# A change to a kernel

A Trainium2 kernel in Tile. Each change is traced through the code before it is run; then its result is given, and at the end why.

## The inputs

From the reference program:

~~~python
D_MODEL = 1024
BATCH = 1
SEQ = 512
DEPTH = 2
D_MIX = D_MODEL
D_SGU = D_MIX // 2
SGU_GROUPS = 4
SGU_GROUP_DIM = D_SGU // SGU_GROUPS
CHUNK = 128
D_ATTN = D_MIX - D_SGU
N_HEADS = 4
HEAD_DIM = D_ATTN // N_HEADS // 2
V_HEAD_DIM = 2 * HEAD_DIM
ROT_DIM = HEAD_DIM // 4
ROPE_THETA = 500000.0
Q_BLOCK = 128
D_FF = 2816
CONV_WIDTH = 3
EPS = 1e-6
D_IN = 2 * D_SGU + 3 * D_ATTN
_first_inputs = first_inputs
_narrow_inputs = first_inputs
DEPTH_2 = 1
D_RNN = D_MODEL // 2
RNN_BLOCKS = 8
RNN_BLOCK = D_RNN // RNN_BLOCKS
CONV_WIDTH_2 = 4
LRU_C = 8.0
N_HEADS_2 = 8
HEAD_DIM_2 = 64
N_KV = 2
REP = N_HEADS_2 // N_KV
D_ATT = N_HEADS_2 * HEAD_DIM_2
CMP_LEN = 32
CMP_STRIDE = 16
CMP_HIDDEN = 256
SLC_BLOCK = 64
SLC_TOPK = 16
WINDOW = 512
Q_BLOCK_2 = 64
D_FF_2 = 4 * D_MODEL
NEG = -1e30
FORCED = 1e4
_drawn_inputs = setup_inputs
def setup_inputs(seed=0):
    out = dict(first_inputs(seed))
    for name, value in second_inputs(seed + 1).items():
        if name != "x":
            out[name + "_2"] = value
    return out
def setup_inputs(seed=0):
    import zlib
    import numpy as np
    out = dict(_drawn_inputs(seed))
    spreads = {}
    factors = {'ada_b_2': 4.934,
     'conv_b_2': 7.848,
     'lru_ba_2': 64.0,
     'lru_bx_2': 24.291,
     'cmp_pos_k_2': 8.0,
     'cmp_pos_v_2': 3.628,
     'norm_rnn_out_2': 4.921,
     'norm_att_out_2': 4.714,
     'post_norm_mix_2': 3.405,
     'pre_norm_mlp_2': 3.27,
     'post_norm_mlp_2': 3.619}
    for name, (base, spread) in spreads.items():
        noise = np.random.default_rng([zlib.crc32(name.encode()), seed]).standard_normal(out[name].shape)
        drawn = base * np.exp(spread * noise) if base else spread * noise
        out[name] = __import__('jax').numpy.asarray(drawn.astype(out[name].dtype))
    for name, factor in factors.items():
        out[name] = (out[name] * factor).astype(out[name].dtype)
    return out
~~~

## The kernel

This version passes the check below. Parts that the changes do not touch are left out, as marked.

~~~python
import concourse.bass as bass
import concourse.tile as tile
from concourse import mybir
import numpy as np
F32 = mybir.dt.float32
F32R = mybir.dt.float32r
I32 = mybir.dt.int32
AF = mybir.ActivationFunctionType
ALU = mybir.AluOpType
AX = mybir.AxisListType
PSUM = bass.MemoryType.PSUM
P = 128
S = 512
D = 1024
KD = D // P
NT = S // P
EPS = 1e-6
BIG = 1e30
DEPTH = 2
FF = 2816
NFF = FF // P
GROUPS = ((0, 8), (8, 16), (16, 22))
# ... lines 23 to 25 left out
NCMP = 31
SCALE = 0.125
LAM_INIT = [0.8 - 0.6 * float(np.exp(-0.3 * l)) for l in range(DEPTH)]
SLOPES = [float(np.float32(2.0 ** (-(h + 1)))) for h in range(HEADS2)]
OFFS = (0, 512, 896, 1152)
TRI = 1280
def _fm(w):
    k, m = w.shape
    return w.reshape(k // P, P, m // P, P).transpose(2, 1, 0, 3).reshape(m // P, P, (k // P) * P)
def _tm(w, step):
    k, n = w.shape
    return w.reshape(k // P // step, step, P, n).transpose(0, 2, 1, 3).reshape(k // P // step, P, step * n)
def _cols(v):
    return np.asarray(v).reshape(-1, P).T
# ... lines 40 to 118 left out
STEPS = "a0 k1 a1 k2 a2 k3 a3 v0 v1 b04 n0 u0 u1 u2 u3 s0 s1 s2 s3 y0 y1 y2 y3 y4 y5 y6 y7"
CUT = None
STEPS2 = "b0 q1 w0 b1 q2 w1 p0 h0 c0 h1 c1 x0 x1 h2 c2 l0 q3 x2 h3 c3 p1 l1 x3 g0 l2 h4 c4 g1 l3 h5 c5 g2 g3 h6 c6 o0 n0 h7 c7"
ONE_BANKS = (3, 2, 2, 1)
ONE = dict(X=16, V=8, QK=10, p=8, pt=4, rp=4, OT=4, vt=4, u=4)
_dbg = None
def program(tc, a, at, out):
    nc = tc.nc
    count = [0]
    def dbg(name, ap):
        if _dbg is not None:
            _dbg(nc, name, ap)
    def nm(s):
        count[0] += 1
        return f"{s}_{count[0]}"
    import contextlib
    with contextlib.ExitStack() as ctx:
        const = ctx.enter_context(tc.tile_pool(name="const", bufs=1))
        wp = ctx.enter_context(tc.tile_pool(name="weights", bufs=3))
        scope = {}
        def enter(stack, name, banks, **bufs):
            scope["pool"] = stack.enter_context(tc.tile_pool(name=name, bufs=1, reuse_waits="tile"))
            scope["bufs"] = bufs
            scope["ps"] = stack.enter_context(tc.tile_pool(name="ps_" + name, bufs=1, space=PSUM, reuse_waits="tile"))
            scope["banks"] = dict(zip(("mm", "sc", "tr", "o"), banks))
        def tl(shape, dt, tag, bufs=None):
            return scope["pool"].tile(shape, dt, tag=tag, name=nm(tag), bufs=bufs or scope["bufs"][tag])
        def bank(tag="mm"):
            return scope["ps"].tile([P, 512], F32, tag=tag, name=nm(tag), bufs=scope["banks"][tag])
        def t2(tag, dt=F32R):
            return tl([P, 512], dt, tag)
        def wide(tag, n=512):
            return tl([P, 528], F32, tag)[:, :n]
        def small(n, tag, bufs):
            return tl([P, 16], F32, tag, bufs)[:, :n]
        def sqt():
            return wp.tile([P, 512], F32, tag="sq", name=nm("sq"), bufs=2)
        def ctile(shape, name, dt=F32):
            return const.tile(shape, dt, name=name, tag=name)
        V, A, G, T = nc.vector, nc.scalar, nc.gpsimd, nc.tensor
        def tt(e, o, i0, i1, op):
            e.tensor_tensor(o, i0, i1, op=op)
        def stt(o, i0, s, i1, op0, op1, **kw):
            V.scalar_tensor_tensor(o, i0, s, i1, op0, op1, **kw)
        def gscale(o, i, s, plus=0.0):
            G.tensor_scalar(o, i, s, plus, op0=ALU.mult, op1=ALU.add)
        def fr(ap):
            return ap.bitcast(F32)
        h = ctile([P, KD, S], "h")
        vec = ctile([P, a["vec"].shape[1]], "vec")
        with tc.high_priority():
            nc.sync.dma_start(vec, a["vec"])
            nc.sync.dma_start(h[:, 0, :], a["x"][:, 0, :])
        def col(n, j=0, w=1):
            return vec[:, at[n] + j:at[n] + j + w]
        ident = ctile([P, P], "ident")
        ones = ctile([P, P], "ones")
        G.memset(ones, 1.0)
        G.affine_select(out=ident, in_=ones, pattern=[[1, P]], base=0, channel_multiplier=-1,
                        compare_op=ALU.is_equal, fill=0.0)
        eps = ctile([P, 1], "eps")
        G.memset(eps, EPS)
        AHEAD = 260
        def prep(src, n=1024):
            with tc.high_priority(offset=AHEAD):
                raw = wp.tile([P, 1024], F32, tag="raw", name=nm("raw"), bufs=3)
                nc.sync.dma_start(raw[:, :n], src)
                hi = wp.tile([P, 1024], F32R, tag="whi", name=nm("whi"), bufs=3)
                gscale(hi[:, :n], raw[:, :n], 1.0)
                lo = wp.tile([P, 1024], F32R, tag="wlo", name=nm("wlo"), bufs=3)
                tt(V, lo[:, :n], raw[:, :n], fr(hi[:, :n]), ALU.subtract)
            return hi, lo
        def mm3(o, sh, sl, mh, ml, first, last):
            T.matmul(o, sh, mh, start=first, stop=False)
            T.matmul(o, sh, ml, start=False, stop=False)
            T.matmul(o, sl, mh, start=False, stop=last)
        def fm_k(o, w, X, kk, k, nk):
            c = slice(kk * P, kk * P + P)
            mm3(o, w[0][:, c], w[1][:, c], X[k][0], X[k][1], k == 0, k == nk - 1)
        def fm_group(srcs, X, tags):
            ws = [prep(s) for s in srcs]
            os = [bank(t) for t in tags]
            for k in range(KD):
                for o, w in zip(os, ws):
                    fm_k(o, w, X, k, k, KD)
            return os
        def fm(src, X, tag="mm"):
            return fm_group([src], X, [tag])[0]
        def split_scaled(src, gcol, tag):
            hi, lo = t2(tag), t2(tag)
            A.activation(hi, src, AF.Copy, scale=gcol)
            stt(lo, src, gcol, fr(hi), ALU.mult, ALU.subtract)
            return hi, lo
        def split(src, tag):
            hi, lo = t2(tag), t2(tag)
            A.copy(hi, src)
            tt(V, lo, src, fr(hi), ALU.subtract)
            return hi, lo
        class Sums:
            def __init__(self, total, temp=sqt):
                self.temp = temp
                self.acc = wp.tile([P, 512], F32, tag="acc", name=nm("acc"), bufs=2)
                self.n, self.total = 0, total
            def add(self, src, scale=1.0):
                t = self.acc if self.n == 0 else self.temp()
                A.activation(t, src, AF.Square, scale=scale)
                self.n += 1
                if self.n == self.total:
                    self.last = t
                elif self.n > 1:
                    tt(G, self.acc, self.acc, t, ALU.add)
            def columns(self, o, c):
                for t in range(NT):
                    s = slice(t * P, t * P + P)
                    T.matmul(o[:, c + t:c + t + 1], self.acc[:, s], ones[:, 0:1], start=True, stop=False)
                    T.matmul(o[:, c + t:c + t + 1], self.last[:, s], ones[:, 0:1], start=False, stop=True)
        def rstd_col(o, src, n):
            A.activation(o, src, AF.Sqrt, bias=eps, scale=1.0 / n)
            V.reciprocal(o, o)
        def rstd_newton(o, src, n, tag):
            w = src.shape[-1]
            x, t, y = (small(w, tag, 6) for _ in range(3))
            V.tensor_scalar(x, src, 1.0 / n, EPS, op0=ALU.mult, op1=ALU.add)
            V.tensor_scalar(y.bitcast(I32), x.bitcast(I32), -0.5, 1597463007.0, op0=ALU.mult, op1=ALU.add)
            c = 1.0
            for _ in range(3):
                tt(V, t, y, y, ALU.mult)
                tt(V, t, t, x, ALU.mult)
                stt(y, t, 3.0 / (c * c), y, ALU.subtract, ALU.mult)
                c = -0.5 * c * c * c
            V.tensor_scalar(o, y, c, None, op0=ALU.mult)
        def spread(c, tag, d=None, e=V):
            d = sqt() if d is None else d
            for t in range(NT):
                e.tensor_scalar(d[:, t * P:t * P + P], ident, c[:, t:t + 1], 0.0, op0=ALU.mult, op1=ALU.add)
            o = bank(tag)
            T.matmul(o, ones, d, start=True, stop=True)
            return o
        def norm_row(sums, tag):
            o = bank(tag)
            sums.columns(o, 0)
            c = small(NT, "rc", 3)
            rstd_col(c, o[:, 0:NT], D)
            return c, spread(c, tag)
        def row():
            return tl([P, 512], F32, "R", 2)
        mod = ctile([P, 48], "mod")
        silu_c = ctile([P, KD], "silu_c")
        A.activation(silu_c, col("c", 0, KD), AF.Silu)
        def ada_steps():
            for p in range(12):
                acc = wide("rp")
                for k in range(KD):
                    raw = t2("vt", F32)
# ... lines 273 to 286 left out
        stack = contextlib.ExitStack()
# ... lines 288 to 290 left out
        G.affine_select(out=maskT[:, 384:512], in_=maskT[:, 384:512], pattern=[[-1, P]], base=0, channel_multiplier=1,
                        compare_op=ALU.is_ge, fill=BIG)
# ... lines 293 to 314 left out
        def rows(tag="p"):
            x, y, z = (wide(tag) for _ in range(3))
            return [y[:, 384:512], z[:, 0:256], y[:, 0:384], x]
        def stacked(dst, top, bottom):
            nc.sync.dma_start(fr(dst[0:64]), fr(top))
            nc.sync.dma_start(fr(dst[64:128]), fr(bottom))
        def softmax(qs, ks, half, bias, p, mn, Z, z0):
            r = slice(64 * half, 64 * half + 64)
            for i in (3, 2, 1, 0):
# ... lines 324 to 331 left out
        def transposed(p, j):
            o = bank("tr")
            n = 512 - P * j
            for i in range(j, NT):
                T.transpose(o[:, (i - j) * P:(i - j + 1) * P], p[i][:, j * P:j * P + P], ident)
            hi, lo = t2("pt")[:, :n], t2("pt")[:, :n]
            A.copy(hi, o[:, :n])
            tt(V, lo, o[:, :n], fr(hi), ALU.subtract)
            return hi, lo
        def mixer(l, X, sums, on_h):
            li = LAM_INIT[l]
            CR, SR = tl([P, 512], F32, "CR", 1), tl([P, 512], F32, "SR", 1)
# ... lines 344 to 362 left out
            def rope(o):
                raw, sh = wide("rp"), wide("rp")
                A.copy(raw, o)
                V.stream_shuffle(sh, raw, shuf)
                tt(V, raw, o, CR, ALU.mult)
                tt(G, sh, sh, SR, ALU.mult)
                tt(G, raw, raw, sh, ALU.add)
                return raw
            def q_of(o):
                r = rope(o)
                hi, lo = t2("rp"), t2("rp")
                A.activation(hi, r, AF.Copy, scale=-SCALE)
                stt(lo, r, -SCALE, fr(hi), ALU.mult, ALU.subtract)
                qs = [t2("QK"), t2("QK")]
                stacked(qs[0], hi[0:64], lo[0:64])
                stacked(qs[1], lo[64:128], hi[64:128])
                return qs
            def k_of(o):
                r = rope(o)
                hi, lo = t2("rp"), t2("QK")
                A.copy(hi, r)
                tt(V, lo, r, fr(hi), ALU.subtract)
                ks = [t2("QK"), t2("QK")]
                for m in range(2):
                    x = hi[64 * m:64 * m + 64]
                    stacked(ks[m], x, x)
                return [(k, lo) for k in ks]
            def qk(hd):
                return q_of(fm(a[f"w_q{l}"][hd], X)), k_of(fm(a[f"w_k{l}"][hd], X))
            OT, Y = [], [None] * 8
            SL = small(16, "SL", 1)
            def attend(hd, qs, ks):
                mn, Z, c = (small(8, "sa", 6) for _ in range(3))
                p1 = rows()
# ... lines 397 to 418 left out
            def subln(h0, h1):
                c = SL[:, 4 * h0:4 * h1]
                rstd_newton(c, c, P, "nw")
                for hd in range(h0, h1):
                    tt(V, OT[hd], OT[hd], spread(SL[:, 4 * hd:4 * hd + 4], "o", t2("pt", F32), G), ALU.mult)
# ... lines 424 to 426 left out
            R = row()
# ... lines 428 to 440 left out
            VA = []
# ... lines 442 to 446 left out
            VT = []
# ... lines 448 to 475 left out
            U = {}
            def gate_u(g):
                o = fm(a[f"w_u{l}"][g], X)
                U[g] = t2("u", F32)
                tt(V, U[g], o, R, ALU.mult)
                A.activation(U[g], U[g], AF.Gelu_apprx_tanh)
            def sgu(g):
                x = bank()
                d = slice(g * P, g * P + P)
                for c in range(NT):
                    T.matmul(x[:, c * P:c * P + P], VT[c][:, d], ws[:, d], start=True, stop=True)
                y = wide("rp")
                b = bs[:, d].unsqueeze(1).to_broadcast([P, 4, P])
                stt(y.rearrange("p (c q) -> p c q", c=4), x.rearrange("p (c q) -> p c q", c=4), col(f"sgu_norm{l}", g),
                    b, ALU.mult, ALU.add)
                tt(G, U[g], y, U[g], ALU.mult)
            QK = {0: qks}
# ... lines 493 to 516 left out
        HID = ["V"] * 4 + ["QK"] * 5 + ["OT"] * 2 + ["u"] * 2
        def ffn(l, X, sums, on_h):
            R = row()
            hid = {}
            def conv(o, j):
                t = wide("p", 514)
                G.memset(t[:, 0:2], 0.0)
                tt(V, t[:, 2:514], o, R, ALU.mult)
                y = wide("p")
                A.activation(y, t[:, 0:512], AF.Identity, bias=col(f"cb{l}", j), scale=col(f"cw{l}0", j))
                stt(y, t[:, 1:513], col(f"cw{l}1", j), y, ALU.mult, ALU.add)
                stt(y, t[:, 2:514], col(f"cw{l}2", j), y, ALU.mult, ALU.add)
                return y
            def finish(j, og, ov):
                g = conv(og, j)
                A.activation(g, g, AF.Silu)
                v = conv(ov, NFF + j)
                tt(G, g, g, v, ALU.mult)
                hid[j] = split(g, HID[j % len(HID)])
            def up(j, then=None):
                os = fm_group([a[f"w_{n}{l}"][j] for n in "gv"], X, [("mm", "sc", "tr")[j % 3]] * 2)
                if then:
                    then()
                finish(j, *os)
            def down(g0, g1, last):
                n = g1 - g0
                for m in range(KD):
                    w = prep(a[f"w_d{l}"][m][:, g0 * P:g1 * P], n * P)
                    o = bank(("mm", "sc", "tr")[m % 3])
                    for k in range(n):
                        c = slice(k * P, k * P + P)
                        mm3(o, w[0][:, c], w[1][:, c], hid[g0 + k][0], hid[g0 + k][1], k == 0, k == n - 1)
                    tt(V, h[:, m, :], o, h[:, m, :], ALU.add)
                    if last:
                        on_h(m)
            def stats():
                _, Rp = norm_row(sums, "o")
                A.copy(R, Rp)
            for j in range(22):
                up(j, stats if j == 0 else None)
                for _ in range(2 if j > 18 else 1 if j else 0):
                    next(ada_it, None)
                if j == 9:
                    down(*GROUPS[0], False)
                if j == 17:
                    down(*GROUPS[1], False)
            down(*GROUPS[2], True)
        class Next:
            def __init__(self, gain):
                self.gain, self.X, self.sums = gain, {}, Sums(KD)
            def __call__(self, m):
                self.X[m] = split_scaled(h[:, m, :], col(self.gain, m), "X")
                self.sums.add(h[:, m, :])
        nx = Next("attn_norm0")
        for m in range(KD):
            if m > 0:
                nc.sync.dma_start(h[:, m, :], a["x"][:, m, :])
            nx(m)
        fin = [None, None]
        def last(m):
            if m == 0:
                fin[0], fin[1] = Sums(KD), Sums(KD)
            fin[0].add(h[:, m, :])
            fin[1].add(h[:, m, :], col("final_norm", m))
        if CUT == "two":
            G.memset(mod, 0.1)
            for m in range(KD):
                last(m)
        for l in range(DEPTH if CUT != "two" else 0):
            n2 = Next(f"ffn_norm{l}")
            mixer(l, nx.X, nx.sums, n2)
            if CUT == "mixer":
                dump = n2.X[7][1]
                nc.sync.dma_start(out[:, 0, :], fr(dump))
                stack.close()
                return
            nx = Next(f"attn_norm{l + 1}") if l + 1 < DEPTH else None
            ffn(l, n2.X, n2.sums, nx or last)
        stack.close()
        dbg("h1", h)
        stack = contextlib.ExitStack()
        enter(stack, "two", (2, 2, 2, 2), X=16, K=6, qt=2, VV=4, QS=8, PC=2, ATT=4, RNN=4, XR=5, p=6, pt=4, lr=6, bi=1, cp=1)
        def modulated(T8, gains, shift, temp):
            X = []
            for k in range(KD):
                t = temp()
                stt(t, h[:, k, :], gains[:, k:k + 1], T8, ALU.mult, ALU.mult)
                hi, lo = t2("X"), t2("X")
                A.activation(hi, t, AF.Identity, bias=shift[:, k:k + 1])
                stt(lo, t, shift[:, k:k + 1], fr(hi), ALU.add, ALU.subtract)
                X.append((hi, lo))
            return X
        G1 = ctile([P, KD], "G1")
        stt(G1, mod[:, 8:16], 1.0, col("pre_norm_mix", 0, KD), ALU.add, ALU.mult)
        tt(V, G1, G1, col("final_norm", 0, KD), ALU.mult)
        o = bank("tr")
        fin[0].columns(o, 0)
        fin[1].columns(o, 4)
        c12 = ctile([P, 16], "c12")
        rstd_col(c12[:, 0:4], o[:, 0:4], D)
        tt(V, c12[:, 8:12], c12[:, 0:4], c12[:, 0:4], ALU.mult)
        tt(V, c12[:, 8:12], o[:, 4:8], c12[:, 8:12], ALU.mult)
        rstd_col(c12[:, 4:8], c12[:, 8:12], D)
        tt(V, c12[:, 12:16], c12[:, 0:4], c12[:, 4:8], ALU.mult)
        X = modulated(spread(c12[:, 12:16], "tr"), G1, mod[:, 0:8], lambda: wide("lr"))
        base = tl([P, 512], F32, "base", 1)
        G.iota(base, pattern=[[-1, 512]], base=384, channel_multiplier=1, allow_small_or_imprecise_dtypes=True)
        G.affine_select(out=base, in_=base, pattern=[[-1, 512]], base=384, channel_multiplier=1,
                        compare_op=ALU.is_ge, fill=256 * BIG)
        def distances(g):
            b = t2("cp", F32)
            G.iota(b, pattern=[[128, 4], [0, 4], [-16, 32]], base=-31, channel_multiplier=1,
                   allow_small_or_imprecise_dtypes=True)
            bv = b.rearrange("p (i h n) -> p i h n", i=4, h=4)
            for z in range(4):
                gscale(bv[:, :, z, :], bv[:, :, z, :], SLOPES[4 * g + z])
            G.affine_select(out=b, in_=b, pattern=[[128, 4], [0, 4], [-16, 32]], base=-31, channel_multiplier=1,
                            compare_op=ALU.is_ge, fill=BIG)
            return b
        valid = ctile([P, 1], "valid")
        G.affine_select(out=valid, in_=ones[:, 0:1], pattern=[[0, 1]], base=-31, channel_multiplier=1,
                        compare_op=ALU.is_ge, fill=0.0)
# ... lines 639 to 658 left out
        def gelu(x, t):
            A.activation(t, x, AF.Square)
            V.tensor_scalar(t, t, 0.044715, 1.0, op0=ALU.mult, op1=ALU.add)
            tt(V, t, t, x, ALU.mult)
            A.activation(t, t, AF.Tanh, scale=float(np.sqrt(2.0 / np.pi)))
            V.tensor_scalar(t, t, 0.5, 0.5, op0=ALU.mult, op1=ALU.add)
            tt(V, x, x, t, ALU.mult)
        def compress(n, xs):
# ... lines 667 to 702 left out
            for g in range(2):
                o = bank()
                for z in range(2):
                    m, c = slice((2 * z + g) * P, (2 * z + g) * P + P), slice(z * P, z * P + 64)
                    mm3(o[:, 0:64], hh[:, m], hl[:, m], w[0][:, c], w[1][:, c], z == 0, z == 1)
                v = tl([P, 128], F32R, "vc", 2)
                A.copy(v[:, 0:64], o[:, 0:64])
                tt(V, v[:, 64:128], o[:, 0:64], fr(v[:, 0:64]), ALU.subtract)
                vc.append(v)
            return vc
        def keys(src):
            o = fm(a[src][0], X)
            hi, lo = t2("qt"), t2("K")
            A.copy(hi, o)
            tt(V, lo, o, fr(hi), ALU.subtract)
            out = []
            for g in range(2):
                k = t2("K")
                x = hi[64 * g:64 * g + 64]
                stacked(k, x, x)
                out.append((k, lo))
            return out
        QS = {}
        def queries(m):
            o = fm(a["w_q2"][m], X)
            hi, lo = t2("qt"), t2("qt")
            A.activation(hi, o, AF.Copy, scale=-SCALE)
            stt(lo, o, -SCALE, fr(hi), ALU.mult, ALU.subtract)
            for z in range(2):
                q = t2("QS")
                x = [w[64 * z:64 * z + 64] for w in ((hi, lo) if m < 2 else (lo, hi))]
                stacked(q, *x)
                QS[2 * m + z] = q
        PC = {}
        def compressed(g, KC):
            o = bank("sc")
            for i in range(NT):
                for z in range(4):
                    c = (4 * i + z) * 32
# ... lines 742 to 761 left out
        ATT = [None] * 4
        asum = Sums(4, lambda: t2("pt", F32))
        OUT = {}
        def bias_of(hd):
            b = t2("bi", F32)
            gscale(b, base, SLOPES[hd])
            return b
        def unit(hd, b, bias, tag="p"):
            g = hd // 4
            mn, Z = (small(4, "sa", 8) for _ in range(2))
# ... lines 772 to 786 left out
        def combine(hd):
            g, z = hd // 4, hd % 4
            o = OUT.pop(hd)
            r = slice(32 * z, 32 * z + 32)
            T.matmul(o, CK[1][g][r, :], PC[g][0][r, :], start=False, stop=False)
            T.matmul(o, CK[1][g][r, :], PC[g][1][r, :], start=False, stop=True)
            if hd % 2 == 0:
                ATT[hd // 2] = t2("ATT", F32)
            t = t2("pt", F32)
            A.copy(t[0:64], o[64:128])
            s = 64 * (hd % 2)
            tt(V, ATT[hd // 2][s:s + 64], o[0:64], t[0:64], ALU.add)
            if hd % 2 == 1:
                asum.add(ATT[hd // 2])
        sp = tl([P, 32], F32, "sp", 1)
        lam = col("lru_lambda", 0, 4)
        y, x1, x2, ng = sp[:, 0:4], sp[:, 4:8], sp[:, 8:12], sp[:, 12:16]
        V.tensor_scalar(ng, lam, -1.0, None, op0=ALU.mult)
        tt(V, y, lam, ng, ALU.min)
        A.activation(y, y, AF.Exp)
        V.tensor_scalar(x1, y, 2.0, None, op0=ALU.add)
        V.reciprocal(x1, x1)
        tt(V, y, y, x1, ALU.mult)
        tt(V, x1, y, y, ALU.mult)
# ... lines 811 to 815 left out
        V.tensor_scalar(x2, x2, 2.0, None, op0=ALU.mult)
        stt(x2, ng, 0.0, x2, ALU.max, ALU.add)
        sp8, nsp8 = sp[:, 16:20], sp[:, 20:24]
        V.tensor_scalar(sp8, x2, 8.0, None, op0=ALU.mult)
        V.tensor_scalar(nsp8, x2, -8.0, None, op0=ALU.mult)
        RNN, XR = {}, {}
        rsum = Sums(4)
        sp4, nsp4 = sp[:, 24:28], sp[:, 28:32]
        V.tensor_scalar(sp4, sp8, 0.5, None, op0=ALU.mult)
# ... lines 825 to 828 left out
        def gate_rnn(m):
            o = fm(a["w_gr"][m], X)
            RNN[m] = t2("RNN", F32)
            A.copy(RNN[m], o)
        def lru_in(m):
            o = fm(a["w_xr"][m], X)
            t = wide("lr", 516)
            G.memset(t[:, 0:3], 0.0)
            A.copy(t[:, 3:515], o)
            y = t2("XR", F32)
            A.activation(y, t[:, 0:512], AF.Identity, bias=col("conv_b", m), scale=col("conv_w0", m))
            for j in range(1, 4):
                stt(y, t[:, j:j + 512], col(f"conv_w{j}", m), y, ALU.mult, ALU.add)
            XR[m] = y
        def lru_gates(m):
# ... lines 844 to 858 left out
            A.activation(gt[0], aa, AF.Square)
            stt(q, gt[0], 1.0, q, ALU.add, ALU.mult)
            stt(y, gt[1], 1.0, y, ALU.add, ALU.mult)
            A.activation(q, q, AF.Sqrt, scale=0.25)
            tt(G, y, y, q, ALU.mult)
            s = t2("XR", F32)
            V.tensor_tensor_scan(s, aa, y, 0.0, ALU.mult, ALU.add)
            XR[m] = s
        def lru_out():
            for m in range(4):
                A.activation(RNN[m], RNN[m], AF.Gelu_apprx_tanh)
            for m in range(4):
                tt(G, RNN[m], XR[m], RNN[m], ALU.mult)
                rsum.add(RNN[m])
        Y = [None] * 8
        def half_norm(sums, tiles, gain, k0):
            o = bank()
            sums.columns(o, 0)
            c = small(4, "rc", 3)
            rstd_newton(c, o[:, 0:4], 512, "nw")
            R = spread(c, "mm")
            for m in range(4):
                tt(V, tiles[m], tiles[m], R, ALU.mult)
                Y[k0 + m] = split_scaled(tiles[m], col(gain, m), "X")
        KS = [keys("w_ks")]
        queries(0)
        KS.append(keys("w_kw"))
        gates = ctile([P, NT, 24], "gates")
        VV = []
        os = [bank(t) for t in ("mm", "o", "mm", "o")]
        for c in range(4):
            w = prep(a["w_vv"][c], 560)
            for kk in range(2):
                k = 2 * c + kk
                n = slice(280 * kk, 280 * kk + 280)
                for t in range(NT):
                    tok = slice(t * P, t * P + P)
                    mm3(os[t][:, 0:280], X[k][0][:, tok], X[k][1][:, tok], w[0][:, n], w[1][:, n], k == 0, k == KD - 1)
# ... lines 897 to 904 left out
        V.tensor_scalar(gates, gates, 0.5, 0.5, op0=ALU.mult, op1=ALU.add)
        def head(hd):
            bias = bias_of(hd)
            unit(hd, 0, bias)
            unit(hd, 1, bias)
        CK = {}
        def do2(step):
# ... lines 912 to 930 left out
            elif c == "o":
                lru_out()
            elif c == "n":
                half_norm(rsum, RNN, "norm_rnn_out", 0)
        for step in STEPS2.split():
            do2(step)
        for m in range(4):
            dbg(f"rnn{m}", RNN[m])
            dbg(f"nsa{m}", ATT[m])
        half_norm(asum, ATT, "norm_att_out", 4)
        R1 = spread(c12[:, 0:4], "o")
        for k in range(KD):
            stt(h[:, k, :], h[:, k, :], col("final_norm", k), R1, ALU.mult, ALU.mult)
        ysum = Sums(KD)
        YO = []
        w = [[], []]
        for m0, tags in ((0, ("mm", "mm", "mm", "sc")), (4, ("mm", "sc", "mm", "mm"))):
            os = [bank(t) for t in tags]
            for z, n in enumerate("ra"):
                ws = [prep(a[f"w_o2{n}"][m0 // 2 + i]) for i in range(2)]
                for m in range(4):
                    for k in range(4):
                        c = slice((m % 2) * 512 + k * P, (m % 2) * 512 + k * P + P)
                        mm3(os[m], ws[m // 2][0][:, c], ws[m // 2][1][:, c], *Y[4 * z + k], z + k == 0, z + k == 4)
            for o in os:
                y = t2("QS", F32)
                A.copy(y, o)
                ysum.add(y)
                YO.append(y)
        gp = ctile([P, 3 * KD], "gp")
        stt(gp[:, 0:8], mod[:, 16:24], 1.0, col("post_norm_mix", 0, KD), ALU.add, ALU.mult)
        stt(gp[:, 8:16], mod[:, 40:48], 1.0, col("post_norm_mlp", 0, KD), ALU.add, ALU.mult)
        stt(gp[:, 16:24], mod[:, 32:40], 1.0, col("pre_norm_mlp", 0, KD), ALU.add, ALU.mult)
        def residual(ys, sums, g, each, temp):
            _, R = norm_row(sums, "tr")
            for m in range(KD):
                t = temp()
                stt(t, ys[m], g[:, m:m + 1], R, ALU.mult, ALU.mult)
                tt(V, h[:, m, :], h[:, m, :], t, ALU.add)
                each(m)
        xsum = Sums(KD)
        residual(YO, ysum, gp[:, 0:8], lambda m: xsum.add(h[:, m, :]), lambda: wide("lr"))
        dbg("x3", h)
        stack.close()
        stack = contextlib.ExitStack()
        enter(stack, "mlp", (3, 2, 2, 1), X=16, H=36, y2=8, t=6)
        _, T8 = norm_row(xsum, "tr")
        X = modulated(T8, gp[:, 16:24], mod[:, 24:32], lambda: t2("t", F32))
        hid = {}
        def ff1(j):
            o = fm(a["w_f1"][j], X, ("mm", "sc", "tr")[j % 3])
            r = t2("t", F32)
            A.activation(r, o, AF.Relu)
            q = t2("t", F32)
            tt(G, q, r, r, ALU.mult)
            hid[j] = split(q, "H")
        y2 = [t2("y2", F32) for _ in range(KD)]
        fsum = Sums(KD)
        def ff2(g0, g1):
            for m in range(KD):
                w = prep(a["w_f2"][m][:, g0 * P:g1 * P])
                o = bank(("mm", "sc", "tr")[m % 3])
                for k in range(8):
                    c = slice(k * P, k * P + P)
                    mm3(o, w[0][:, c], w[1][:, c], hid[g0 + k][0], hid[g0 + k][1], k == 0, k == 7)
                if g0 == 0:
                    A.copy(y2[m], o)
                else:
                    tt(V, y2[m], o, y2[m], ALU.add)
                if g1 == 32:
                    fsum.add(y2[m])
        if CUT == "two":
            for j in range(3):
                ff1(j)
            nc.sync.dma_start(out[:, 0, :], fr(hid[2][1]))
            stack.close()
            return
        for j in range(10):
            ff1(j)
        for g in range(4):
            ff2(8 * g, 8 * g + 8)
            for j in range(8 * g + 10, min(8 * g + 18, 32)):
                ff1(j)
        def store(m):
            nc.sync.dma_start(out[:, m, :], h[:, m, :])
        residual(y2, fsum, gp[:, 8:16], store, lambda: t2("t", F32))
        stack.close()
def kernel(**inputs):
    import concourse.bacc as _bacc
    from concourse.bass_utils import run_bass_kernel_spmd as _run
    arrays, at = _layout(inputs)
    nc = _bacc.Bacc("TRN2", target_bir_lowering=False, num_devices=1)
    a, ins = {}, {}
    for n, v in arrays.items():
        ins[f"in_{n}_dram"] = v
        a[n] = nc.dram_tensor(f"in_{n}_dram", v.shape, mybir.dt.from_np(v.dtype), kind="ExternalInput").ap()
    out = nc.dram_tensor("out_0_dram", (P, KD, S), F32, kind="ExternalOutput").ap()
    with tile.TileContext(nc, schedule_with_timeline_sim=True) as tc:
        program(tc, a, at, out)
    r = _run(nc, [ins], core_ids=[0])
    got = r.results[0]["out_0_dram"]
    return got.transpose(2, 1, 0).reshape(1, S, D)
~~~

## The check

Each version is built for the chip and then run in the instruction-level simulator with its race detector on. The run must end, and the outputs must be finite and agree with the reference within bounds. A version can fail by a data race, a semaphore race, a deadlock, NaN or inf, wrong values, a read of memory that it has not written, or a refusal by the build. The simulator fills memory that was never written with NaN and refuses most reads of bytes that still belong to an earlier tile. Tile gives a tile its slot at its first write; tiles of one tag take their slots in the order in which the code first writes them, while other ready work may be reordered; a deadlock over slots is found when the kernel is built.

## Change 1, to the kernel above

~~~diff
--- before.py
+++ after.py
@@ -179,6 +179,7 @@
         eps = ctile([P, 1], "eps")
         G.memset(eps, EPS)
         AHEAD = 260
+        HALVES = slice(0, 256), slice(256, 512)
         def prep(src, n=1024):
             with tc.high_priority(offset=AHEAD):
                 raw = wp.tile([P, 1024], F32, tag="raw", name=nm("raw"), bufs=3)
@@ -215,23 +216,30 @@
             tt(V, lo, src, fr(hi), ALU.subtract)
             return hi, lo
         class Sums:
-            def __init__(self, total, temp=sqt):
-                self.temp = temp
-                self.acc = wp.tile([P, 512], F32, tag="acc", name=nm("acc"), bufs=2)
-                self.n, self.total = 0, total
-            def add(self, src, scale=1.0):
-                t = self.acc if self.n == 0 else self.temp()
-                A.activation(t, src, AF.Square, scale=scale)
-                self.n += 1
-                if self.n == self.total:
-                    self.last = t
-                elif self.n > 1:
+            def __init__(self, total, temp=sqt, acc=None, extra=None, apart=1):
+                self.temp, self.extra, self.apart, self.total = temp, extra or temp, apart, total
+                self.acc = acc() if acc else wp.tile([P, 512], F32, tag="acc", name=nm("acc"), bufs=2)
+                self.n, self.halves, self.parts = 0, 0, [self.acc]
+            def add(self, write, ts=slice(0, 512)):
+                if ts.start == 0:
+                    self.n += 1
+                    apart = self.n > self.total - self.apart
+                    t = self.acc if self.n == 1 else (self.extra if apart else self.temp)()
+                    if apart:
+                        self.parts.append(t)
+                else:
+                    self.halves += 1
+                    t = self.parts[self.halves]
+                write(t[:, ts])
+                if 1 < self.n <= self.total - self.apart:
                     tt(G, self.acc, self.acc, t, ALU.add)
-            def columns(self, o, c):
-                for t in range(NT):
-                    s = slice(t * P, t * P + P)
-                    T.matmul(o[:, c + t:c + t + 1], self.acc[:, s], ones[:, 0:1], start=True, stop=False)
-                    T.matmul(o[:, c + t:c + t + 1], self.last[:, s], ones[:, 0:1], start=False, stop=True)
+            def square(self, src, scale=1.0, ts=slice(0, 512)):
+                self.add(lambda t: A.activation(t, src, AF.Square, scale=scale), ts)
+        def columns(o, groups, tiles=range(NT)):
+            todo = [(p, c + n, t) for i in range(max(len(q.parts) for q, _ in groups)) for q, c in groups
+                    for p in q.parts[i:i + 1] for n, t in enumerate(tiles)]
+            for i, (p, c, t) in enumerate(todo):
+                T.matmul(o[:, c:c + 1], p[:, t * P:t * P + P], ones[:, 0:1], start=i == 0, stop=i == len(todo) - 1)
         def rstd_col(o, src, n):
             A.activation(o, src, AF.Sqrt, bias=eps, scale=1.0 / n)
             V.reciprocal(o, o)
@@ -247,16 +255,17 @@
                 stt(y, t, 3.0 / (c * c), y, ALU.subtract, ALU.mult)
                 c = -0.5 * c * c * c
             V.tensor_scalar(o, y, c, None, op0=ALU.mult)
-        def spread(c, tag, d=None, e=V):
+        def spread(c, tag, d=None, e=V, o=None):
             d = sqt() if d is None else d
-            for t in range(NT):
+            n = c.shape[-1]
+            for t in range(n):
                 e.tensor_scalar(d[:, t * P:t * P + P], ident, c[:, t:t + 1], 0.0, op0=ALU.mult, op1=ALU.add)
-            o = bank(tag)
-            T.matmul(o, ones, d, start=True, stop=True)
+            o = bank(tag)[:, 0:n * P] if o is None else o
+            T.matmul(o, ones, d[:, 0:n * P], start=True, stop=True)
             return o
         def norm_row(sums, tag):
             o = bank(tag)
-            sums.columns(o, 0)
+            columns(o, [(sums, 0)])
             c = small(NT, "rc", 3)
             rstd_col(c, o[:, 0:NT], D)
             return c, spread(c, tag)
@@ -540,15 +549,22 @@
                 finish(j, *os)
             def down(g0, g1, last):
                 n = g1 - g0
-                for m in range(KD):
-                    w = prep(a[f"w_d{l}"][m][:, g0 * P:g1 * P], n * P)
-                    o = bank(("mm", "sc", "tr")[m % 3])
+                steps = [(m, slice(0, 512)) for m in range(KD)]
+                if last and l == DEPTH - 1:
+                    steps[6:] = [(m, ts) for ts in HALVES for m in (6, 7)]
+                ws, os = {}, {}
+                for m, ts in steps:
+                    if ts.start == 0:
+                        ws[m] = prep(a[f"w_d{l}"][m][:, g0 * P:g1 * P], n * P)
+                        os[m] = bank(("mm", "sc", "tr")[m % 3])
+                    w, o = ws[m], os[m]
                     for k in range(n):
                         c = slice(k * P, k * P + P)
-                        mm3(o, w[0][:, c], w[1][:, c], hid[g0 + k][0], hid[g0 + k][1], k == 0, k == n - 1)
-                    tt(V, h[:, m, :], o, h[:, m, :], ALU.add)
+                        mm3(o[:, ts], w[0][:, c], w[1][:, c], hid[g0 + k][0][:, ts], hid[g0 + k][1][:, ts],
+                            k == 0, k == n - 1)
+                    tt(V, h[:, m, ts], o[:, ts], h[:, m, ts], ALU.add)
                     if last:
-                        on_h(m)
+                        on_h(m, ts) if l == DEPTH - 1 else on_h(m)
             def stats():
                 _, Rp = norm_row(sums, "o")
                 A.copy(R, Rp)
@@ -566,18 +582,18 @@
                 self.gain, self.X, self.sums = gain, {}, Sums(KD)
             def __call__(self, m):
                 self.X[m] = split_scaled(h[:, m, :], col(self.gain, m), "X")
-                self.sums.add(h[:, m, :])
+                self.sums.square(h[:, m, :])
         nx = Next("attn_norm0")
         for m in range(KD):
             if m > 0:
                 nc.sync.dma_start(h[:, m, :], a["x"][:, m, :])
             nx(m)
         fin = [None, None]
-        def last(m):
+        def last(m, ts=slice(0, 512)):
             if m == 0:
-                fin[0], fin[1] = Sums(KD), Sums(KD)
-            fin[0].add(h[:, m, :])
-            fin[1].add(h[:, m, :], col("final_norm", m))
+                fin[0], fin[1] = (Sums(KD, apart=2, extra=lambda: t2("X", F32)) for _ in range(2))
+            fin[0].square(h[:, m, ts], ts=ts)
+            fin[1].square(h[:, m, ts], col("final_norm", m), ts=ts)
         if CUT == "two":
             G.memset(mod, 0.1)
             for m in range(KD):
@@ -596,29 +612,41 @@
         dbg("h1", h)
         stack = contextlib.ExitStack()
         enter(stack, "two", (2, 2, 2, 2), X=16, K=6, qt=2, VV=4, QS=8, PC=2, ATT=4, RNN=4, XR=5, p=6, pt=4, lr=6, bi=1, cp=1)
-        def modulated(T8, gains, shift, temp):
-            X = []
+        c12 = ctile([P, 24], "c12")
+        def modulated(X, ts, T8, gains, shift, temp):
             for k in range(KD):
-                t = temp()
-                stt(t, h[:, k, :], gains[:, k:k + 1], T8, ALU.mult, ALU.mult)
-                hi, lo = t2("X"), t2("X")
+                t = temp()[:, ts]
+                stt(t, h[:, k, ts], gains[:, k:k + 1], T8, ALU.mult, ALU.mult)
+                if ts.start == 0:
+                    X.append((t2("X"), t2("X")))
+                hi, lo = (w[:, ts] for w in X[k])
                 A.activation(hi, t, AF.Identity, bias=shift[:, k:k + 1])
                 stt(lo, t, shift[:, k:k + 1], fr(hi), ALU.add, ALU.subtract)
-                X.append((hi, lo))
-            return X
+        def rstd_half(o, v):
+            A.activation(o, v, AF.Sqrt, scale=1.0 / D)
+            V.reciprocal(o, o)
         G1 = ctile([P, KD], "G1")
         stt(G1, mod[:, 8:16], 1.0, col("pre_norm_mix", 0, KD), ALU.add, ALU.mult)
         tt(V, G1, G1, col("final_norm", 0, KD), ALU.mult)
-        o = bank("tr")
-        fin[0].columns(o, 0)
-        fin[1].columns(o, 4)
-        c12 = ctile([P, 16], "c12")
-        rstd_col(c12[:, 0:4], o[:, 0:4], D)
-        tt(V, c12[:, 8:12], c12[:, 0:4], c12[:, 0:4], ALU.mult)
-        tt(V, c12[:, 8:12], o[:, 4:8], c12[:, 8:12], ALU.mult)
-        rstd_col(c12[:, 4:8], c12[:, 8:12], D)
-        tt(V, c12[:, 12:16], c12[:, 0:4], c12[:, 4:8], ALU.mult)
-        X = modulated(spread(c12[:, 12:16], "tr"), G1, mod[:, 0:8], lambda: wide("lr"))
+        X = []
+        for z, ts in enumerate(HALVES):
+            o = bank("tr")
+            columns(o, [(fin[0], 0), (fin[1], 2)], (2 * z, 2 * z + 1))
+            s1, s2 = c12[:, 2 * z:2 * z + 2], c12[:, 4 + 2 * z:6 + 2 * z]
+            v, c = c12[:, 8 + 2 * z:10 + 2 * z], c12[:, 12 + 2 * z:14 + 2 * z]
+            V.tensor_scalar(v, o[:, 0:2], EPS, EPS * EPS * D, op0=ALU.mult, op1=ALU.add)
+            tt(V, v, o[:, 2:4], v, ALU.add)
+            rstd_half(c, v)
+            V.tensor_copy(s1, o[:, 0:2])
+            V.tensor_copy(s2, o[:, 2:4])
+            modulated(X, ts, spread(c, "o"), G1, mod[:, 0:8], lambda: wide("lr"))
+        rstd_col(c12[:, 0:4], c12[:, 0:4], D)
+        for _ in range(2):
+            tt(V, c12[:, 4:8], c12[:, 4:8], c12[:, 0:4], ALU.mult)
+        gp = ctile([P, 3 * KD], "gp")
+        stt(gp[:, 0:8], mod[:, 16:24], 1.0, col("post_norm_mix", 0, KD), ALU.add, ALU.mult)
+        stt(gp[:, 8:16], mod[:, 40:48], 1.0, col("post_norm_mlp", 0, KD), ALU.add, ALU.mult)
+        stt(gp[:, 16:24], mod[:, 32:40], 1.0, col("pre_norm_mlp", 0, KD), ALU.add, ALU.mult)
         base = tl([P, 512], F32, "base", 1)
         G.iota(base, pattern=[[-1, 512]], base=384, channel_multiplier=1, allow_small_or_imprecise_dtypes=True)
         G.affine_select(out=base, in_=base, pattern=[[-1, 512]], base=384, channel_multiplier=1,
@@ -710,8 +738,18 @@
                 tt(V, v[:, 64:128], o[:, 0:64], fr(v[:, 0:64]), ALU.subtract)
                 vc.append(v)
             return vc
+        first = {}
+        def project_first(names):
+            ws = [prep(src) for src in names.values()]
+            os = [bank(t) for t in ("mm", "mm", "sc")]
+            for ts in HALVES:
+                for k in range(KD):
+                    for o, w in zip(os, ws):
+                        c = slice(k * P, k * P + P)
+                        mm3(o[:, ts], w[0][:, c], w[1][:, c], X[k][0][:, ts], X[k][1][:, ts], k == 0, k == KD - 1)
+            first.update(zip(names, os))
         def keys(src):
-            o = fm(a[src][0], X)
+            o = first.pop(src)
             hi, lo = t2("qt"), t2("K")
             A.copy(hi, o)
             tt(V, lo, o, fr(hi), ALU.subtract)
@@ -724,7 +762,7 @@
             return out
         QS = {}
         def queries(m):
-            o = fm(a["w_q2"][m], X)
+            o = first.pop(m) if m in first else fm(a["w_q2"][m], X)
             hi, lo = t2("qt"), t2("qt")
             A.activation(hi, o, AF.Copy, scale=-SCALE)
             stt(lo, o, -SCALE, fr(hi), ALU.mult, ALU.subtract)
@@ -797,7 +835,7 @@
             s = 64 * (hd % 2)
             tt(V, ATT[hd // 2][s:s + 64], o[0:64], t[0:64], ALU.add)
             if hd % 2 == 1:
-                asum.add(ATT[hd // 2])
+                asum.square(ATT[hd // 2])
         sp = tl([P, 32], F32, "sp", 1)
         lam = col("lru_lambda", 0, 4)
         y, x1, x2, ng = sp[:, 0:4], sp[:, 4:8], sp[:, 8:12], sp[:, 12:16]
@@ -869,17 +907,18 @@
                 A.activation(RNN[m], RNN[m], AF.Gelu_apprx_tanh)
             for m in range(4):
                 tt(G, RNN[m], XR[m], RNN[m], ALU.mult)
-                rsum.add(RNN[m])
+                rsum.square(RNN[m])
         Y = [None] * 8
         def half_norm(sums, tiles, gain, k0):
             o = bank()
-            sums.columns(o, 0)
+            columns(o, [(sums, 0)])
             c = small(4, "rc", 3)
             rstd_newton(c, o[:, 0:4], 512, "nw")
             R = spread(c, "mm")
             for m in range(4):
                 tt(V, tiles[m], tiles[m], R, ALU.mult)
                 Y[k0 + m] = split_scaled(tiles[m], col(gain, m), "X")
+        project_first({"w_ks": a["w_ks"][0], 0: a["w_q2"][0], "w_kw": a["w_kw"][0]})
         KS = [keys("w_ks")]
         queries(0)
         KS.append(keys("w_kw"))
@@ -941,79 +980,124 @@
         R1 = spread(c12[:, 0:4], "o")
         for k in range(KD):
             stt(h[:, k, :], h[:, k, :], col("final_norm", k), R1, ALU.mult, ALU.mult)
-        ysum = Sums(KD)
-        YO = []
-        w = [[], []]
-        for m0, tags in ((0, ("mm", "mm", "mm", "sc")), (4, ("mm", "sc", "mm", "mm"))):
+        sums = [Sums(KD, apart=2, temp=lambda: t2("pt", F32), acc=lambda: wide("lr"), extra=lambda: wide("p"))
+                for _ in range(3)]
+        Z = [t2("QS", F32) for _ in range(KD)]
+        def y_out(o, m, ts):
+            g = gp[:, m:m + 1]
+            sums[0].square(o[:, ts], ts=ts)
+            sums[1].square(o[:, ts], g, ts=ts)
+            sums[2].add(lambda t: stt(t, o[:, ts], g, h[:, m, ts], ALU.mult, ALU.mult), ts)
+            A.activation(Z[m][:, ts], o[:, ts], AF.Copy, scale=g)
+        full = slice(0, 512)
+        for ms, tags in (((0, 1, 2, 3), ("mm", "mm", "sc", "sc")), ((4, 5), ("mm", "mm")), ((6, 7), ("sc", "sc"))):
             os = [bank(t) for t in tags]
-            for z, n in enumerate("ra"):
-                ws = [prep(a[f"w_o2{n}"][m0 // 2 + i]) for i in range(2)]
-                for m in range(4):
-                    for k in range(4):
-                        c = slice((m % 2) * 512 + k * P, (m % 2) * 512 + k * P + P)
-                        mm3(os[m], ws[m // 2][0][:, c], ws[m // 2][1][:, c], *Y[4 * z + k], z + k == 0, z + k == 4)
-            for o in os:
-                y = t2("QS", F32)
-                A.copy(y, o)
-                ysum.add(y)
-                YO.append(y)
-        gp = ctile([P, 3 * KD], "gp")
-        stt(gp[:, 0:8], mod[:, 16:24], 1.0, col("post_norm_mix", 0, KD), ALU.add, ALU.mult)
-        stt(gp[:, 8:16], mod[:, 40:48], 1.0, col("post_norm_mlp", 0, KD), ALU.add, ALU.mult)
-        stt(gp[:, 16:24], mod[:, 32:40], 1.0, col("pre_norm_mlp", 0, KD), ALU.add, ALU.mult)
-        def residual(ys, sums, g, each, temp):
-            _, R = norm_row(sums, "tr")
-            for m in range(KD):
-                t = temp()
-                stt(t, ys[m], g[:, m:m + 1], R, ALU.mult, ALU.mult)
-                tt(V, h[:, m, :], h[:, m, :], t, ALU.add)
-                each(m)
-        xsum = Sums(KD)
-        residual(YO, ysum, gp[:, 0:8], lambda m: xsum.add(h[:, m, :]), lambda: wide("lr"))
+            ws = {}
+            halved = ms[0] == 6
+            if not halved:
+                todo = [(n, m, full) for n in range(2) for m in ms]
+            else:
+                todo = [(n, m, ts) for ts in HALVES for n in range(2) for m in ms]
+            for n, m, ts in todo:
+                if m % 2 == 0 and ts.start == 0:
+                    ws[n, m // 2] = prep(a["w_o2" + "ra"[n]][m // 2])
+                w = ws[n, m // 2]
+                for k in range(4):
+                    c = slice((m % 2) * 512 + k * P, (m % 2) * 512 + k * P + P)
+                    y = [q[:, ts] for q in Y[4 * n + k]]
+                    mm3(os[m - ms[0]][:, ts], w[0][:, c], w[1][:, c], *y, n + k == 0, n + k == 4)
+                if n == 1 and halved:
+                    y_out(os[m - ms[0]], m, ts)
+            if not halved:
+                for o, m in zip(os, ms):
+                    y_out(o, m, full)
+        Rs = []
+        cy = tl([P, 16], F32, "cy", 1)
+        for z, ts in enumerate(HALVES):
+            o = bank("tr")
+            columns(o, list(zip(sums, (0, 2, 4))), (2 * z, 2 * z + 1))
+            q = 8 * z
+            r, u, v, c = (cy[:, q + 2 * i:q + 2 * i + 2] for i in range(4))
+            A.activation(r, o[:, 0:2], AF.Sqrt, bias=eps, scale=1.0 / D)
+            V.reciprocal(r, r)
+            tt(V, u, o[:, 2:4], r, ALU.mult)
+            stt(u, o[:, 4:6], 2.0, u, ALU.mult, ALU.add)
+            tt(V, u, u, r, ALU.mult)
+            tt(V, v, u, c12[:, 4 + 2 * z:6 + 2 * z], ALU.add)
+            rstd_col(c, v, D)
+            b = bank("o")
+            spread(r, None, o=b[:, 0:256])
+            spread(c, None, o=b[:, 256:512])
+            Rs.append(b)
+        X = []
+        for z, ts in enumerate(HALVES):
+            for k in range(KD):
+                if z == 0:
+                    X.append((t2("X"), t2("X")))
+                t = wide("lr")[:, ts]
+                tt(V, t, Z[k][:, ts], Rs[z][:, 0:256], ALU.mult)
+                tt(G, h[:, k, ts], h[:, k, ts], t, ALU.add)
+                stt(t, h[:, k, ts], gp[:, 16 + k:17 + k], Rs[z][:, 256:512], ALU.mult, ALU.mult)
+                hi, lo = (w[:, ts] for w in X[k])
+                A.activation(hi, t, AF.Identity, bias=mod[:, 24 + k:25 + k])
+                stt(lo, t, mod[:, 24 + k:25 + k], fr(hi), ALU.add, ALU.subtract)
         dbg("x3", h)
-        stack.close()
-        stack = contextlib.ExitStack()
-        enter(stack, "mlp", (3, 2, 2, 1), X=16, H=36, y2=8, t=6)
-        _, T8 = norm_row(xsum, "tr")
-        X = modulated(T8, gp[:, 16:24], mod[:, 24:32], lambda: t2("t", F32))
         hid = {}
+        HID2 = ["K"] * 3 + ["VV"] * 2 + ["qt", "PC"] + ["XR"] * 2 + ["RNN"] * 2 + ["ATT"] * 2 + ["p"] * 3
+        def relu2(j, o):
+            r = wide("lr")
+            A.activation(r, o, AF.Relu)
+            q = wide("lr")
+            tt(G, q, r, r, ALU.mult)
+            hid[j] = split(q, HID2[j % len(HID2)])
         def ff1(j):
-            o = fm(a["w_f1"][j], X, ("mm", "sc", "tr")[j % 3])
-            r = t2("t", F32)
-            A.activation(r, o, AF.Relu)
-            q = t2("t", F32)
-            tt(G, q, r, r, ALU.mult)
-            hid[j] = split(q, "H")
-        y2 = [t2("y2", F32) for _ in range(KD)]
-        fsum = Sums(KD)
+            relu2(j, fm(a["w_f1"][j], X, ("mm", "sc", "tr", "o")[j % 4]))
+        y2 = [t2("QS", F32) for _ in range(KD)]
+        fsum = Sums(KD, apart=2, temp=lambda: t2("pt", F32))
         def ff2(g0, g1):
-            for m in range(KD):
-                w = prep(a["w_f2"][m][:, g0 * P:g1 * P])
-                o = bank(("mm", "sc", "tr")[m % 3])
+            steps = [(m, full) for m in range(KD)]
+            if g1 == 32:
+                steps[6:] = [(m, ts) for ts in HALVES for m in (6, 7)]
+            ws, os = {}, {}
+            for m, ts in steps:
+                if ts.start == 0:
+                    ws[m] = prep(a["w_f2"][m][:, g0 * P:g1 * P])
+                    os[m] = bank(("mm", "sc", "tr", "o")[m % 4])
+                w, o = ws[m], os[m]
                 for k in range(8):
                     c = slice(k * P, k * P + P)
-                    mm3(o, w[0][:, c], w[1][:, c], hid[g0 + k][0], hid[g0 + k][1], k == 0, k == 7)
+                    mm3(o[:, ts], w[0][:, c], w[1][:, c], hid[g0 + k][0][:, ts], hid[g0 + k][1][:, ts], k == 0, k == 7)
                 if g0 == 0:
                     A.copy(y2[m], o)
                 else:
-                    tt(V, y2[m], o, y2[m], ALU.add)
+                    tt(V, y2[m][:, ts], o[:, ts], y2[m][:, ts], ALU.add)
                 if g1 == 32:
-                    fsum.add(y2[m])
+                    fsum.square(y2[m][:, ts], ts=ts)
+                    A.activation(y2[m][:, ts], y2[m][:, ts], AF.Copy, scale=gp[:, 8 + m:9 + m])
+        project_first({j: a["w_f1"][j] for j in range(3)})
+        for j in range(3):
+            relu2(j, first.pop(j))
         if CUT == "two":
-            for j in range(3):
-                ff1(j)
             nc.sync.dma_start(out[:, 0, :], fr(hid[2][1]))
             stack.close()
             return
-        for j in range(10):
+        for j in range(3, 10):
             ff1(j)
         for g in range(4):
             ff2(8 * g, 8 * g + 8)
             for j in range(8 * g + 10, min(8 * g + 18, 32)):
                 ff1(j)
-        def store(m):
-            nc.sync.dma_start(out[:, m, :], h[:, m, :])
-        residual(y2, fsum, gp[:, 8:16], store, lambda: t2("t", F32))
+        for z, ts in enumerate(HALVES):
+            o = bank("tr")
+            columns(o, [(fsum, 0)], (2 * z, 2 * z + 1))
+            r = cy[:, 8 * z:8 * z + 2]
+            rstd_col(r, o[:, 0:2], D)
+            R = spread(r, "o")
+            for m in range(KD):
+                t = y2[m][:, ts]
+                tt(V, t, t, R, ALU.mult)
+                tt(G if m % 3 == 1 else V, t, h[:, m, ts], t, ALU.add)
+                nc.sync.dma_start(out[:, m, ts], t)
         stack.close()
 def kernel(**inputs):
     import concourse.bacc as _bacc
~~~

### Trace

1. Hunks in order.
- `HALVES`: token slices 0:256 and 256:512.
- `Sums`: `parts`, `apart`, half writes; free `columns` with one `start` per bank.
- `spread`: width `n*P`, optional `o`; `norm_row` calls `columns`.
- `down`: in the last layer m=6,7 run in halves; PSUM mm/sc/tr.
- `Next`, `last`: `square`; `fin` extras on tag "X" of scope one.
- Scope two entry: `c12` 24 wide, halved `modulated`, `gp` moved up; banks tr, o.
- `project_first`, `keys`, `queries`: three raw slots, banks mm, mm, sc.
- `asum`, `rsum`, `half_norm`: renames.
- Output projection: three `Sums` on pt/lr/p, `Z` on QS, `cy`, `Rs` on "o".
- MLP: scope "mlp" removed; `HID2` reuses scope-two tags; `y2` on QS; halved tail and stores.

2. `columns` and the written-bits. With one group and apart=1, `parts` = [acc, last]; `todo` writes acc to columns 0..3, then last to 0..3. Only the first matmul has `start`. The Trainium skill, "PSUM — Partial Sum Buffer", states that such a matmul clears the bits of the whole bank on the quadrants written and that later matmuls overwrite where the bit is clear. All outputs span 128 partitions, so columns 1..3 overwrite and the second part adds. With three groups, columns 0..5 are disjoint and behave alike.

3. Halved banks in `down`, `project_first`, `ff2`. Is a group still open when the second half's `start` clears the bank? In `down`, half 0 of m=6 ends at `k == n - 1` before half 1 starts; data is kept, only bits clear. In `project_first` the three banks are separate tiles and all k of half 0 precede half 1. In the output projection `todo` runs both n for half 0 first; start is `n + k == 0`, stop at n=1, k=3. No partial sum is overwritten.

4. `Sums.add` with total 8, apart=2. n=1 writes acc; n=2..6 write temp and add; steps (6,h0), (7,h0) give n=7, 8 and `parts[1]`, `parts[2]`; (6,h1) gives halves=1, `parts[1]`; (7,h1) gives `parts[2]`. Every byte of both extras is written before `columns` reads that half's tiles.

5. `fin` extras on "X" (16 slots): the 16 `n2.X` tiles have their last readers in `up(21)`, before the last `down`, so four slots free up. These tiles belong to scope one but are read by `columns` after `stack.close()`. Before the change only `wp` tiles crossed this line. What the builder does with a read of a closed pool's tile is not printed and the Trainium skill does not say. If release follows all accessors, scope-two writes in the same bytes wait for both `columns` calls. The loop reads the extras again at z=1, after z=0 has written scope-two "tr", "o", "lr" and "X" tiles. The z=1 `columns` needs only a "tr" slot (2) and scope-one data, and z=0's tile is freed by `tensor_copy` into `c12`, so no dataflow cycle exists. This stays an open risk.

6. Entry arithmetic. Old: r1=(S1/D+e)^-½, r2=(S2·r1²/D+e)^-½; 1/(r1r2)² = S2/D + e·S1/D + e². New: v = e·S1 + e²D + S2, `scale=1.0 / D`: identical. `s1` lands in `c12[:, 0:4]`, becomes r1 by `rstd_col`; `c12[:, 4:8]` becomes S2·r1², the square sum of h after `final_norm`. `R1 = spread(c12[:, 0:4], "o")` still reads r1. Each new VectorE operation takes one PSUM input at most.

7. `project_first` at entry: three `prep` fill raw/whi/wlo (3 each); banks mm×2, sc×1 within 2 each. `keys("w_ks")`, `queries(0)`, `keys("w_kw")` pop all three, before `os` needs mm again. Other calls of `keys` would sit in left-out lines; none is printed.

8. Output projection weights. ms=(0..3): preps at (0,0), (0,1), (1,0), (1,1), each consumed in order, so the fourth waits only on the first. ms=(6,7): ws[0,3], ws[1,3] both live over two halves, 2 of 3 slots. Banks: groups two and three wait for `y_out` of group one, whose needs follow.

9. Slots for `y_out`. "lr": three accs of 6. "p": six extras of 6; their readers are `columns`, and nothing else printed takes "p" before `hid[13]`. "pt": temps freed by the GpSimd add. "QS": eight `Z` of 8, the queries being dead after the heads. `fin` held both "acc" slots of `wp` until entry; `asum`, `rsum` follow, then `fsum`.

10. Statistics. h' = h + g·y·r, so Σh'² = Σh² + 2rΣ(g·y·h) + r²Σ(g·y)². Code: u = o[2:4]·r, u = 2·o[4:6] + u, u·r, plus `c12[:, 4+2z:6+2z]`. It matches; `sums[2]` reads h after the R1 scaling and before the later update. `spread(r, None, o=b[:, 0:256])` and the second spread are complete single matmuls; two `b` fill "o" (2).

11. New X on "X" (16): `Y` holds 16 tiles whose last readers are the (6,7) matmuls, all earlier. `t` serves twice, ordered by tile dependence. `y2` takes QS slots after `Z` is read at z=1.

12. `HID2` has 16 entries, two tiles each: K 6/6, VV 4/4, qt 2/2, PC 2/2, XR 4/5, RNN 4/4, ATT 4/4, p 6/6. j and j+16 share a tag. Order: ff1 0..9, ff2(0,8), ff1 10..17. j=16,17 need four K slots; hid 0..2 were freed by ff2(0,8). After ff2(8,16): j=18 K (2 left), 19,20 VV, 21 qt, 22 PC, 23,24 XR (hid 7, 8 freed), 25 RNN (hid 9, 10 freed). After ff2(16,24): 26 RNN, 27,28 ATT, 29..31 p, freed by ff2(8,16). No wait points forward. Persistent K tiles: `keys` twice makes 6 K tiles, dead after the heads. VV and PC allocations are left out; their slots size to the largest tile, so any growth cannot be summed.

13. PSUM in the MLP: second `project_first` uses mm, mm, sc; "o" at j=3 waits for `Rs`, read by the X loop before. In the last `ff2`, m=6 on tr and m=7 on o stay live over halves, one slot each of two; the tail's `bank("tr")` and `spread(r, "o")` take the other slot at z=0.

14. Tail. `fsum` apart=2 with `extra = temp` on "pt": two live of 4. `square` precedes the gain copy on ScalarE in program order, with Tile's dependence on `y2[m]`. `y2·gp·R + h` equals the old residual; `cy[:, 8z:8z+2]` is rewritten after its earlier reads. Stores cover all m and both halves.

15. Weighing. Arithmetic, written-bits and slot counts close on printed lines. The riskiest new access is `columns(o, [(fin[0], 0), (fin[1], 2)], ...)` reading scope-one "X" tiles past `stack.close()`; their bytes are fully written by `last(m, ts)`, and the reads depend on nothing in scope two but a "tr" slot. Second comes SBUF growth from `cy` and possibly VV/PC. No fault is certain on the printed lines, so the forecast is a pass, with a refusal or stale-tile read at the scope boundary as the main alternative.

Verdict before the run: it passes the check (chance of passing: 57 in 100).

### Result

The version passed the check.

## Why change 1 passed

A near version read memory that it had not written, or went out of bounds:

~~~text
RuntimeError: Attempt to read data for sbuf tensor X_1778_9456 (id: 1451) accessed memory that's potentially conflicting with
  - X_1259_6461 (line 145, 
~~~

From that version to this one:

~~~diff
--- before.py
+++ after.py
@@ -220,5 +220,5 @@
                 self.temp, self.extra, self.apart, self.total = temp, extra or temp, apart, total
                 self.acc = acc() if acc else wp.tile([P, 512], F32, tag="acc", name=nm("acc"), bufs=2)
-                self.n, self.parts, self.cur = 0, [self.acc], None
+                self.n, self.halves, self.parts = 0, 0, [self.acc]
             def add(self, write, ts=slice(0, 512)):
                 if ts.start == 0:
@@ -229,5 +229,6 @@
                         self.parts.append(t)
                 else:
-                    t = self.parts[self.n - self.total + self.apart]
+                    self.halves += 1
+                    t = self.parts[self.halves]
                 write(t[:, ts])
                 if 1 < self.n <= self.total - self.apart:
~~~

The easiest place to break was the half-write branch of `Sums.add`. With total 8 and apart=2 the calls end as (6, first half), (7, first half), (6, second half), (7, second half). The first two give n=7 and n=8 and append `parts[1]` and `parts[2]`. The second halves do not advance `self.n`. The lines `self.halves += 1` and `t = self.parts[self.halves]` send them to `parts[1]` and then `parts[2]`, so columns 256:512 of both tiles are written.

The near version used `self.parts[self.n - self.total + self.apart]`. At both second halves this is 8 - 8 + 2 = 2. Both wrote `parts[2]`, and columns 256:512 of `parts[1]` were never written. The extras of `fin` come from `t2("X", F32)`, in slots that earlier "X" tiles had held. The second `columns(o, [(fin[0], 0), (fin[1], 2)], ...)` call, z=1, reads token tiles 2 and 3 of every part, which are those columns. The message fits: a read of `X_1778_9456` met memory of `X_1259_6461`. The first is likely `parts[1]` of `fin[0]`; the message does not name the instruction.

The rule comes from the check and the message: most reads of bytes that still belong to an earlier tile are refused, and this one was. The index arithmetic comes from the code. On a chip the near version would likely have summed stale data and lost the m=6 squares of tokens 256:512; not run.

The trace in hindsight. Step 4 decided it: it ran `Sums.add` by hand and found both extras fully written. Step 9 is false in "nothing else printed takes "p" before `hid[13]`": `unit` and `rows` default to `tag="p"`; those tiles belong to the heads and come earlier, so six extras in 6 slots still hold. Steps 7 and 12 rested in part on left-out lines, and step 5 on a guess about release. Step 5 is also false in "only `wp` tiles crossed this line": `const` tiles such as `h`, `vec` and `mod` crossed it too; what is new is a tile of the closed pool. The result settles, for the build and the simulator, the read of scope-one "X" tiles after `stack.close()` and the SBUF growth. Step 15 ranked that scope boundary as the main risk; the near version failed at likely the same read, but through the index in `add`.

To carry over. When a change splits the last steps of a loop into interleaved halves, run the index that picks the destination tile by hand for each second half, and confirm that every column of every tile later read has a writer under that tile's name.
